# A change to a kernel

A Trainium2 kernel in Tile. Each change is traced through the code before it is run; then its result is given, and at the end why.

## The inputs

From the reference program:

~~~python
D_MODEL = 1024
BATCH = 1
SEQ = 1024
DEPTH = 1
DEC_BATCH = 8
DEC_SEQ = 1
PAST_LEN = 8192
PAGE_SIZE = 128
META = 16
CHUNK = 64
CONV_W = 4
M_HEADS = 4
M_DK = 128
M_DV = 256
G_HEADS = 8
G_DK = 128
G_DV = 128
M_QK = M_HEADS * M_DK
M_V = M_HEADS * M_DV
G_QK = G_HEADS * G_DK
G_V = G_HEADS * G_DV
D_MIX = M_V + G_V
CONV_CH = 2 * G_QK + G_V
IN_SIZES = (M_QK, M_QK, M_V, M_V, M_V, M_HEADS, M_HEADS, G_QK, G_QK, G_V, G_V, G_HEADS, G_HEADS)
IN_COLS = sum(IN_SIZES)
IN_SPLITS = tuple(int(s) for s in np.cumsum(IN_SIZES)[:-1])
EPS = 1e-6
kernel_name = "hymba_mlstm_gdn_decoder_step"
_drawn_inputs = setup_inputs
def setup_inputs(seed: int = 0) -> dict:
    key = jax.random.key(seed)
    ks = jax.random.split(key, 20)
    nrm = jax.random.normal
    dt = jnp.exp(jax.random.uniform(ks[17], (DEPTH, G_HEADS), minval=np.log(1e-3), maxval=np.log(1e-1)))
    return {
        "x_prompt": nrm(ks[0], (BATCH, SEQ, D_MODEL), jnp.float32),
        "x_sample": nrm(ks[1], (DEC_BATCH, DEC_SEQ, D_MODEL), jnp.float32),
        "state_mlstm_C": 0.1 * nrm(ks[2], (DEPTH, DEC_BATCH, M_HEADS, M_DK, M_DV), jnp.float32),
        "state_mlstm_n": 0.5 * nrm(ks[3], (DEPTH, DEC_BATCH, M_HEADS, M_DK), jnp.float32),
        "state_mlstm_m": 0.5 * nrm(ks[4], (DEPTH, DEC_BATCH, M_HEADS), jnp.float32),
        "state_gdn_S": 0.1 * nrm(ks[5], (DEPTH, DEC_BATCH, G_HEADS, G_DK, G_DV), jnp.float32),
        "state_gdn_conv": nrm(ks[6], (DEPTH, DEC_BATCH, CONV_W - 1, CONV_CH), jnp.float32),
        "meta_tokens": nrm(ks[7], (META, D_MODEL), jnp.float32),
        "norm_w": 1.0 + 0.05 * nrm(ks[8], (DEPTH, D_MODEL), jnp.float32),
        "w_in": nrm(ks[9], (DEPTH, D_MODEL, IN_COLS), jnp.float32) * D_MODEL ** -0.5,
        "b_igate": -2.0 + 0.1 * nrm(ks[10], (DEPTH, M_HEADS), jnp.float32),
        "b_fgate": 3.0 + 0.5 * nrm(ks[11], (DEPTH, M_HEADS), jnp.float32),
        "w_mlstm_norm": 1.0 + 0.05 * nrm(ks[12], (DEPTH, M_V), jnp.float32),
        "conv_w": nrm(ks[13], (DEPTH, CONV_W, CONV_CH), jnp.float32) * CONV_W ** -0.5,
        "a_log": jnp.log(jax.random.uniform(ks[14], (DEPTH, G_HEADS), minval=1.0, maxval=16.0)),
        "dt_bias": dt + jnp.log(-jnp.expm1(-dt)),
        "w_gdn_norm": 1.0 + 0.05 * nrm(ks[15], (DEPTH, G_DV), jnp.float32),
        "w_out": nrm(ks[16], (DEPTH, D_MIX, D_MODEL), jnp.float32) * D_MIX ** -0.5,
        "final_norm_w": 1.0 + 0.05 * nrm(ks[18], (D_MODEL,), jnp.float32),
    }
def setup_inputs(seed=0):
    import zlib
    import numpy as np
    out = dict(_drawn_inputs(seed))
    spreads = {}
    factors = {'w_mlstm_norm': 5.292, 'w_gdn_norm': 2.735}
    for name, (base, spread) in spreads.items():
        noise = np.random.default_rng([zlib.crc32(name.encode()), seed]).standard_normal(out[name].shape)
        drawn = base * np.exp(spread * noise) if base else spread * noise
        out[name] = __import__('jax').numpy.asarray(drawn.astype(out[name].dtype))
    for name, factor in factors.items():
        out[name] = (out[name] * factor).astype(out[name].dtype)
    return out
~~~

## The kernel

This version passes the check below. Parts that the changes do not touch are left out, as marked.

~~~python
from bisect import bisect_right
from contextlib import ExitStack
import numpy as np
import concourse.bacc as bacc
import concourse.bass as bass
import concourse.tile as tile
from concourse import mybir
from concourse._compat import with_exitstack
from concourse.bass_utils import run_bass_kernel_spmd
F32 = mybir.dt.float32
F32R = mybir.dt.float32r
I32 = mybir.dt.int32
# ... lines 13 to 15 left out
DRAM = bass.MemoryType.DRAM
P = 128
D = 1024
KT = D // P
META = 16
SEQ = 1024
NS = 8
TP = META + SEQ
NT = TP + NS
MH, GH = 4, 8
# ... lines 26 to 48 left out
class Plan:
# ... lines 50 to 53 left out
        self.done, self.place, self.read = {}, {}, {}
# ... lines 55 to 64 left out
    def split(self, t, size, old=None):
        pitch = t.ap[0][0] if old is not None else 1 << 40
        self.parts[t.tensor.name] = pitch, size
        if old:
            for i in range(pitch // size + 1):
                self.read[t.tensor.name, i] = self.read.get(old, 0.0)
# ... lines 71 to 146 left out
        if any(self.key(x) in self.psum for x in (*ins, out)):
# ... lines 148 to 150 left out
        self.read[t.tensor.name] = self.old[t.tensor.name] = self.read.get(old, 0.0) + self.LAT
# ... lines 152 to 159 left out
    def room(self, tag, bufs):
        names = self.banks.get(tag)
        return self.last.get(names[-bufs], (0.0, ""))[0] + self.LAT if names else 0.0
    def add(self, gen, wait=0.45):
        self.threads.append([gen, 0.0, wait])
# ... lines 165 to 207 left out
class Ring:
    def __init__(self, plan, make, bufs):
        self.plan, self.make, self.idle, self.names = plan, make, list(range(bufs)), {}
    def can(self, k=1):
        return len(self.idle) >= k
    def get(self, *args):
        i = self.idle.pop(0)
        t = self.make(i, *args)
        self.old, self.names[i] = self.names.get(i), t.tensor.name
        self.plan.follow(t, self.old)
        return i, t
    def free(self, i):
        self.idle.append(i)
# ... lines 221 to 223 left out
ISPLIT = (8, 10, 12)
RISE = (4, 6, 3)
# ... lines 226 to 231 stand in the diff
        t += [QG + P * h, KG + P * h, VG + P * h]
    for h in range(MH):
# ... lines 234 to 238 left out
def chunk(c):
    return (0, META) if c == 0 else (META + P * (c - 1), P)
@with_exitstack
def hymba_kernel(ctx: ExitStack, tc: tile.TileContext, a: dict, o: dict):
    nc = tc.nc
    plan = Plan()
    dve, act, pool, pe = (
        Engine(plan, n, e) for n, e in (("dve", nc.vector), ("act", nc.scalar), ("pool", nc.gpsimd), ("pe", nc.tensor)))
    sp = Engine(plan, "sp", nc.sync)
    ctx.enter_context(tc.manual_schedule())
    cp = ctx.enter_context(tc.tile_pool(name="cp", bufs=1))
    dr = ctx.enter_context(tc.tile_pool(name="dr", bufs=1, space=DRAM))
    ps = ctx.enter_context(tc.tile_pool(name="ps", bufs=4, space=PSUM))
# ... lines 252 to 256 left out
    def room(tag):
        return plan.room(tag, BANKS[tag])
    def pst(name):
        return bank("s", name)
    def pst2(name):
        return bank("k", name)
    ident = cp.tile([P, P], F32, name="ident")
# ... lines 264 to 277 left out
    wp = ctx.enter_context(tc.tile_pool(name="wp", bufs=2))
    wrs = []
    def load_w(src, name, wr=None):
# ... lines 281 to 286 left out
        def split(ks, part, eng=dve):
            if not hl:
                hl.extend(wp.tile([P, KT, P], F32R, tag=f"w{i}", name=f"w{i}{name}") for i in "hl")
            wh, wl = hl
            if part == 0:
                act.copy(wh[:, ks], wr[:, ks])
            else:
                eng.tensor_tensor(out=wl[:, ks], in0=wr[:, ks], in1=wh[:, ks].bitcast(F32), op=ALU.subtract)
# ... lines 295 to 302 left out
    def project(name, block, b, hl, evac, need=None, end=None, apart=False):
        (c0, n), (wh, wl) = block, hl
        ks = [i for i in range(NCH) if chunk(i)[0] < c0 + n and sum(chunk(i)) > c0]
        yield lambda: all(("xc", i) in done for i in ks)
        yield max(xdone[i] for i in ks)
# ... lines 308 to 317 left out
    def flush():
        while ready():
            need, evac, end = evacq.pop(0)
# ... lines 321 to 324 left out
    def late_evacs():
        while not (("x",) in done and not evacq):
            yield lambda: ready() or ("x",) in done and not evacq
            flush()
# ... lines 329 to 341 left out
    gp = ctx.enter_context(tc.tile_pool(name="gp", bufs=1))
# ... lines 343 to 356 left out
    wk = ctx.enter_context(tc.tile_pool(name="wk", bufs=2))
    ebuf = []
    for i in range(2):
        ebuf.append(gp.tile([P, 8, P], F32, name=f"ebuf{i}"))
    db = gp.tile([P, 8, P], F32, name="db")
    wa = gp.tile([P, 4, P], F32, name="wa")
    wb = gp.tile([P, 4, P], F32, name="wb")
    hst = gp.tile([P, GH + MH, 8], F32, name="hst")
    rsg = [(gp.tile([P, 1, 8], F32, name=f"rsm{h}"), 0) for h in range(MH)]
    rsg += [(gp.tile([P, GH, 8], F32, name="rsg"), h) for h in range(1)]
    rsg += [(rsg[MH][0], h) for h in range(1, GH)]
    rst = gp.tile([P, GH, 8], F32, name="rst")
# ... lines 369 to 371 left out
    h_d = dr.tile([2 * MH + GH, P, D], F32, name="h_d")
    hs = gp.tile([P, 16, NS], F32, name="hs")
    def w(tag, shape, name, bufs=2):
# ... lines 375 to 381 left out
        return Ring(plan, lambda i, shape, name, dt=F32: wk.tile([P] + shape, dt, tag=tags[i], name=name, bufs=1), bufs)
    r_cr = ring("cr", 6)
    r_kq, r_v, r_gm, r_N = ring("kq", 3), ring("v", 4), ring("gm", 3), ring("N", 2)
    done = set()
    def has(*key):
        return lambda: key in done
# ... lines 388 to 450 left out
        for _ in range(n):
# ... lines 452 to 492 left out
        for part, eng in ((0, act), (1, dve)):
# ... lines 494 to 605 left out
        C = gtile("C", [NCH, 16])
# ... lines 607 to 699 left out
    convs, tails = [], []
# ... lines 701 to 735 left out
    def in_turn(queue):
        for _ in range(3 * 3 * GH + 2 * (len(BLOCKS_FIRST) - len(BLOCKS_ALL))):
            yield lambda: queue
            yield from queue.pop(0)
    def gdn_jobs(h):
        tiles = []
# ... lines 742 to 747 left out
        for part in (1, 2, 0):
# ... lines 749 to 755 left out
        for c0, c1 in ((0, 3), (3, 6), (6, 9)):
# ... lines 757 to 764 left out
    hd = {}
# ... lines 766 to 769 left out
        hd[h] = dict(gm=gm, gi=gi)
# ... lines 771 to 773 left out
        gm, kq = hd[h]["gm"], hd[h, "P"][0]
        ni, N = r_N.get([NCH, P], f"N{h}")
        kap = w("kap", [4, NCH], f"kap{h}", bufs=4)
        hd[h].update(N=N, ni=ni, kap=kap)
# ... lines 778 to 815 left out
        hd[h].update(nd=nd, ed=ed)
# ... lines 817 to 874 left out
        for k, (rows, pt) in enumerate(pairs("W", n_, second, db, first, 32)):
# ... lines 876 to 878 left out
        for k, (rows, pt) in enumerate(pairs("E1", wa_, at, eb, second, 0)):
# ... lines 880 to 897 left out
    def gdn_chain(h):
        yield lambda: ("M", h) in done and ("P", h, 0) in done
        q_ = hd[h]
        (kq, v, ki, vi), gm, kap, em0, eb = hd[h, "P"], q_["gm"], q_["kap"], q_["em0"], ebuf[h % 2]
# ... lines 902 to 904 left out
        def prepare(c):
            c0, T = chunk(c)
            kc, qc = kq[:, 0, c0 : c0 + T], kq[:, 1, c0 : c0 + T]
            tp, sk, pm = pst(f"tp{h}_{c}"), None, None
# ... lines 909 to 925 left out
        for c in range(NCH):
            c0, T = chunk(c)
            kc, qc = kq[:, 0, c0 : c0 + T], kq[:, 1, c0 : c0 + T]
            kt, vt, pm, tp, sk = pre.pop(c)
# ... lines 930 to 972 left out
    srow = gp.tile([P, 4 * P], F32, name="srow")
# ... lines 974 to 976 left out
    def query_squares(h):
        q = hd[h, "P"][0][:, 1, META:TP]
        for i in range(4):
            yield "act"
            sq, turned = srow[:, 0 : 2 * P], srow[:, 2 * P : 4 * P]
# ... lines 982 to 984 left out
            dve.transpose(turned, sq)
            dve.tensor_reduce(squares[:, h, 8 * i : 8 * i + 8], turned.rearrange("p (b d) -> p b d", d=32), mybir.AxisListType.X, ALU.add)
        done.add(("Q", h))
    def query_norms():
        yield squares
        yield room("k")
        pt = pst2("qsum")
        pe.matmul(pt[:, 0 : 32 * GH], fold, squares.rearrange("p h b -> p (h b)"), start=True, stop=True)
        yield pt
        for r in range(4):
# ... lines 995 to 1003 stand in the diff
            blocks = o_.rearrange("p (c b j) -> p b c j", c=8, b=4)[:, b]
# ... lines 1005 to 1013 stand in the diff
            ki, kq = hd["m", h][0]
            plan.join(kq)
            yield hst
            rs = rsg[h][0][:, 0]
            pool.tensor_tensor(out=rs, in0=hst[:, h, :], in1=mhalf, op=ALU.pow)
            yield rs
            for c in range(8):
                yield "act"
                o_ = kq[:, :, META + P * c : META + P * c + P]
# ... lines 1023 to 1041 stand in the diff
        sp.dma_start(cs, a["s_conv"])
        yield cs
        act.copy(cn[:, :, :, 0:2], cs[:, :, :, 1:3])
        act.copy(cn[:, :, :, 2], usam)
        sp.dma_start(o["s_conv"], cn)
        u = w("sx", [3, 24, NS], "su", bufs=1)
        cwv = cw.rearrange("p (j t) -> p j t", t=4)
        def tap(t):
# ... lines 1050 to 1055 stand in the diff
        r_gm.free(gi1)
# ... lines 1057 to 1062 stand in the diff
        dve.tensor_tensor(out=sqs[:, 2], in0=k, in1=q, op=ALU.mult)
        yield sqs
        yield room("k")
        pt = pst2("ssum")
        pe.matmul(pt[:, 0 : 3 * 64], ones, sqs[:, 0:3].rearrange("p a h b -> p (a h b)"), start=True, stop=True)
# ... lines 1068 to 1074 stand in the diff
        dve.tensor_tensor(out=kn[:, :, 1], in0=q, in1=r[:, 3], op=ALU.mult)
        knf = kn.rearrange("p h i b -> p (h i b)")
# ... lines 1077 to 1079 left out
        eg = sgb[:, :, 20:28].rearrange("p b h -> p h b")
        vb_d = dr.tile([64, P], F32, name="vb_d")
# ... lines 1082 to 1089 stand in the diff
        for h in range(0, GH, 2):
            for x in (*sb, kn):
                yield x
            yield room("k")
            at = pst2(f"sA{h}")
            for i in range(2):
                for b in range(NS):
                    g, j = divmod(b, 4)
                    g = P * (g + 2 * i)
                    pe.matmul(at[32 * j : 32 * j + 32, g : g + P], knf[:, 16 * h : 16 * h + 32], sb[i][:, b, :], start=True, stop=True)
            for i in range(2):
                pool.tensor_tensor(out=sb[i], in0=sb[i], in1=eg[:, h + i].unsqueeze(2).to_broadcast([P, NS, P]), op=ALU.mult)
            yield at
            for i in range(2):
                act.copy(srow[:, 256 * i : 256 * i + 256], at[:, 256 * i : 256 * i + 256])
            yield srow
            yield room("k")
            turned = pst2(f"sT{h}")
# ... lines 1108 to 1110 left out
            for i in range(2):
                hi = h + i
# ... lines 1113 to 1120 left out
                dve.tensor_tensor(out=sn[:, 4, hi], in0=sn[:, 4, hi], in1=sn[:, 5, hi], op=ALU.add)
            yield sn
            yield room("k")
            vp = pst2(f"svt{h}")
            pe.transpose(vp[0 : 2 * NS, 0:P], sn[:, 3, h : h + 2].rearrange("p h b -> p (h b)"), ident)
            vsb = wk.tile([2 * NS, P], F32, tag="vsb", name=f"vsb{h}")
            act.copy(vsb, vp[0 : 2 * NS, 0:P])
            sp.dma_start(vb_d[8 * h : 8 * h + 16], vsb)
            for i in range(2):
                sp.dma_start(vbs[i], vb_d[8 * (h + i) : 8 * (h + i) + 8].partition_broadcast(P))
            for i in range(2):
                hi, s_, vb = h + i, sb[i], vbs[i]
                yield s_
                yield vb
                for b in range(NS):
                    if b % 2 == 0:
                        yield "dve"
                    dve.scalar_tensor_tensor(out=s_[:, b], in0=vb[:, b], scalar=kn[:, hi, 0, b : b + 1], in1=s_[:, b], op0=ALU.mult, op1=ALU.add)
                yield s_, 0.3
                sp.dma_start(o["s_S"][hi], s_)
            if h + 2 < GH:
                yield plan.read[sb[0].tensor.name]
                sp.dma_start(sb[0], a["s_S"][h + 2])
            if h + 2 < GH:
                yield plan.read[sb[1].tensor.name]
                sp.dma_start(sb[1], a["s_S"][h + 3])
        r_gm.free(gi)
        op_ = sn[:, 4]
        dve.tensor_tensor(out=sn[:, 0], in0=op_, in1=op_, op=ALU.mult)
        yield sn, 2.5
# ... lines 1151 to 1168 stand in the diff
            sc = MDK ** -0.5 if part == 1 else 1.0
            def evac(pt, c0, n):
                m = min(c0 + n, TP) - c0
                act.activation(d[:, c0 : c0 + m], pt[:, 0:m], AF.Copy, scale=sc)
# ... lines 1173 to 1187 stand in the diff
        gi, ew = r_gm.get([NCH, P], f"mgm{h}")
        ni, wq = r_N.get([NCH, P], f"mwq{h}")
        sp.dma_start(ew, rows_d[1, NCH * (8 + h) : NCH * (9 + h)].partition_broadcast(P))
# ... lines 1191 to 1202 left out
        yield has("mQ", h)
        kq = hd["m", h][0][1]
        yield kq
        qt = wq[:, 1:NCH, :].rearrange("p c t -> p (c t)")
        for c in range(0, SEQ, 512):
            pool.tensor_tensor(out=qt[:, c : c + 512], in0=qt[:, c : c + 512], in1=kq[:, 1, META + c : META + c + 512], op=ALU.mult)
# ... lines 1209 to 1218 stand in the diff
        def prepare(c):
            c0, T = chunk(c)
# ... lines 1221 to 1235 stand in the diff
                dve.tensor_tensor(out=pm, in0=up[:, 3 * P : 4 * P], in1=ew[:, c, :], op=ALU.mult)
            pre[c] = kt, va, pm, up
# ... lines 1238 to 1241 left out
        for c in range(NCH):
            T = chunk(c)[1]
            kt, va, pm, up = pre.pop(c)
            pe.matmul(up[:, 0:257], kt[0:T], va[0:T, 0:257], start=True, stop=True)
            if c > 0:
                nm = pst(f"mnm{h}_{c}")
                pe.matmul(nm[:, 0:257], wq[:, c, :], Cc[:, 0:257], start=True, stop=False)
                pe.matmul(nm[:, 0:257], pm, va[:, 0:257], start=False, stop=True)
            Cn = w("C", [258], f"C{h}_{c}")
# ... lines 1251 to 1289 left out
    def mlstm_sample():
# ... lines 1291 to 1294 left out
        decb = sgb[:, :, 0:4].rearrange("p b h -> p h b")
# ... lines 1296 to 1302 left out
        pt = pst2("msum")
# ... lines 1304 to 1306 left out
        dve.tensor_tensor(out=t[:, 3], in0=p2[:, 1], in1=decb, op=ALU.mult)
# ... lines 1308 to 1311 left out
        kw = t[:, 5]
        dve.tensor_tensor(out=kw, in0=k, in1=wsb, op=ALU.mult)
        dve.tensor_tensor(out=t[:, 6], in0=n0, in1=decb, op=ALU.mult)
        dve.tensor_tensor(out=t[:, 6], in0=t[:, 6], in1=kw, op=ALU.add)
        sp.dma_start(o["s_n"], t[:, 6])
        qf = q.rearrange("p h b -> p (h b)")
        vb_d = dr.tile([MH, 2, NS, P], F32, name="mvb_d")
        num = t[:, 8:10]
        sb = (db, ebuf[0])
        for i in range(2):
            sp.dma_start(sb[i], a["s_C"][0, i])
        for h in range(MH):
            yield room("k")
            vp = pst2(f"mvt{h}")
            vsb = wk.tile([2 * NS, P], F32, tag="vsb", name=f"mvsb{h}")
            for i in range(2):
                pe.transpose(vp[0:NS, P * i : P * i + P], msam[:, 2 + i, h], ident)
            act.copy(vsb[0:NS], vp[0:NS, 0:P])
            sp.dma_start(vb_d[h, 0], vsb[0:NS])
            vsb = wk.tile([2 * NS, P], F32, tag="vsb", name=f"mvsc{h}")
            act.copy(vsb[0:NS], vp[0:NS, P : 2 * P])
            sp.dma_start(vb_d[h, 1], vsb[0:NS])
            for x in sb:
                yield x
            yield room("k")
            qt = pst2(f"mqc{h}")
            for i in range(2):
                for b in range(NS):
                    g, j = divmod(b, 4)
                    g = P * (g + 2 * i)
                    pe.matmul(qt[32 * j : 32 * j + 32, g : g + P], qf, sb[i][:, b, :], start=True, stop=True)
            for i in range(2):
                pool.tensor_tensor(out=sb[i], in0=sb[i], in1=decb[:, h].unsqueeze(2).to_broadcast([P, NS, P]), op=ALU.mult)
            vb = ebuf[1]
            sp.dma_start(vb, vb_d[h, 0].partition_broadcast(P))
# ... lines 1347 to 1364 stand in the diff
                    if b % 2 == 0:
                        yield "dve"
                    dve.scalar_tensor_tensor(out=s_[:, b], in0=vb[:, b], scalar=kw[:, h, b : b + 1], in1=s_[:, b], op0=ALU.mult, op1=ALU.add)
                yield s_, 0.3
# ... lines 1369 to 1374 stand in the diff
        dve.tensor_tensor(out=t[:, 10:12], in0=num, in1=num, op=ALU.mult)
        yield t
        ms = pst2("mms")
        for i in range(2):
            pe.matmul(ms[:, 0:32], ones, t[:, 10 + i].rearrange("p h b -> p (h b)"), start=i == 0, stop=i == 1)
# ... lines 1380 to 1386 stand in the diff
    NO = SEQ + NS
    HALF = SEQ // 2
# ... lines 1389 to 1392 left out
    y_d = dr.tile([GH, P, SEQ], F32, name="y_d")
    s_d = dr.tile([GH, P, HALF], F32, name="s_d")
    c_d = dr.tile([GH, P, 5, HALF], F32, name="c_d")
    for t, size in ((y_d, P * SEQ), (s_d, P * HALF), (c_d, 5 * P * HALF)):
        plan.split(t, size)
    slots = {}
    def slot(k):
        if k not in slots:
            r, n = (r_kq, 2) if k < 6 else (r_N, 1)
# ... lines 1402 to 1407 left out
    def gate(kt_, wcol):
# ... lines 1409 to 1414 left out
        hi, ht = r_gm.get([8, P], f"ht{kt_}")
# ... lines 1416 to 1427 left out
        for a_ in range(4):
            yield "dve"
            to = y[:, 0:SEQ].rearrange("p (c a i) -> p a c i", c=8, a=4)[:, a_]
# ... lines 1431 to 1464 left out
    def silu_evac(name, g, to=None):
        def evac(pt, c0, n):
            d = slice(c0 - META, c0 - META + n)
            ti, th = r_cr.get([354], f"th{name}_{c0}")
# ... lines 1469 to 1475 left out
    def z_job(h):
        def store(i, g, d):
            yield g
            if d.stop == NO:
                act.activation(gs[:, 8 + h, :], g[:, SEQ - d.start :], AF.Copy, scale=wgh)
                d = slice(d.start, SEQ)
                done.add(("z", h))
            sp.dma_start(g_d[h][:, d], g[:, 0 : d.stop - d.start])
            r_cr.free(i)
        def evac(pt, c0, n):
            i, g = r_cr.get([354], f"z{h}_{c0}")
# ... lines 1487 to 1489 left out
            plan.add(store(i, g, slice(c0 - META, c0 - META + n)))
        return dict(
            src=a["wt"][40 + h], name=f"z{h}", blocks=BLOCKS_GATE, need=r_cr.can, cond=None, evac=lambda: evac, end=None)
    def head_norms():
# ... lines 1494 to 1503 stand in the diff
            yield plan.read[t.tensor.name]
            sp.dma_start(t, o_d[h])
            yield rsg[MH + h][0]
            yield t
            for c in range(8):
# ... lines 1509 to 1516 stand in the diff
    def gate_jobs():
        def tile_(key, name):
            hd[key] = r_v.get([NO], name)
            return hd[key][1]
        for j in range(2 * MH):
            def evac_o(j=j):
                to = tile_(("to", j), f"to{j}")
                plan.add(gate(j, wmq[:, j : j + 1]))
                def evac(pt, c0, n):
                    d = slice(c0 - META, c0 - META + n)
                    act.activation(to[:, d], pt[:, 0:n], AF.Tanh, scale=0.5)
                return evac
            def end_z(j=j):
                r_v.free(hd["to", j][0])
                done.add(("zm", j))
            yield dict(src=a["wt"][48 + 2 * j], name=f"o{j}", blocks=BLOCKS_GATE, cond=r_v.can, evac=evac_o, end=None)
            yield dict(
                src=a["wt"][49 + 2 * j], name=f"zm{j}", blocks=BLOCKS_GATE, need=r_cr.can, cond=r_v.can,
                evac=lambda j=j: silu_evac(f"zm{j}", tile_(("mg", j), f"mg{j}"), hd["to", j][1]), end=end_z)
    ADD, SUB = ALU.add, ALU.subtract
    PRODUCTS = (
# ... lines 1538 to 1547 left out
    fwb = db.rearrange("p a b -> p (a b)")
    junk = wa.rearrange("p a b -> p (a b)")
# ... lines 1550 to 1569 stand in the diff
            plan.split(t, D, old.tensor.name)
            plan.war.add(t.tensor.name)
            region.extend(t[:, D * i : D * i + D] for i in range(8))
        done.add(("region",))
        yield from region[0:10]
    def weight_loads():
        where = places()
        for q in [((r, 1), i) for i in range(NI) for r in range(2)] + [((r, 0), i) for r in range(2) for i in range(NI)]:
            for t in where:
                if hasattr(t, "tensor"):
                    break
                yield t
            (r, c), i = q
            if c == 0:
                yield has("used", r, (2 - r) * i)
            raw[q] = t.rearrange("p (k c) -> p k c", k=2)
            sp.dma_start(raw[q], a["wo"][r, c, i])
            if len(raw) % 2 == 0:
                yield None
        done.add(("raw",))
    def pair(n):
        if n < DEEP:
            pairs.append([wp.tile([P, D], F32R, tag=f"w{i}", name=f"ow{i}{n}") if n < 2 else r_v.get([D], f"ow{i}{n}", F32R)[1] for i in "hl"])
            plan.war.update(t.tensor.name for t in pairs[n])
        return [t.rearrange("p (k c) -> p k c", k=2) for t in pairs[n % DEEP]]
    def right_sums():
        n, users = 0, []
        for p, ((b1, b2, op), _) in enumerate(PRODUCTS):
            for i in range(NI):
                yield lambda: (b1, i) in raw and (b2 is None or (b2, i) in raw)
                if b2 is None:
                    sources[n] = raw[b1, i]
                else:
# ... lines 1603 to 1610 stand in the diff
                        pool.tensor_tensor(out=src, in0=raw[b1, i], in1=raw[b2, i], op=op)
                    for k in range(2 if p >= 4 else 0):
                        yield "dve"
                        dve.tensor_tensor(out=src[:, k], in0=raw[b1, i][:, k], in1=raw[b2, i][:, k], op=op)
                    sources[n] = src
                    users.append(n)
                n += 1
    def right_splits():
        for n in range(NP * NI):
            yield lambda: n in sources
            yield has("item", n - (2 if n < 2 else DEEP))
            if n == 2:
                yield has("x")
                yield lambda: r_v.can(2)
            yield sources[n]
            wh, wl = pair(n)
            for k in range(2):
                act.copy(wh[:, k], sources[n][:, k])
            for k in range(2):
                dve.tensor_tensor(out=wl[:, k], in0=sources[n][:, k], in1=wh[:, k].bitcast(F32), op=ALU.subtract)
            right[n] = wh, wl
    def left_loads():
        for p in range(1, NP):
            t, c = LEFT[p]
            for k in range(8):
                yield lambda: ("used", p - 1, k) in done and (p == 1 or ("y", k) in done)
                sp.dma_start(slots[k][1].bitcast(F32), t[k] if c is None else t[k, :, c])
                done.add(("left", p, k))
    def left_splits():
        for p in range(1, NP):
            for k in range(8):
                yield has("left", p, k)
                high, low = slots[k]
                yield low
                yield "act"
                act.copy(high, low.bitcast(F32))
                yield high
                yield "dve"
                dve.tensor_tensor(out=low, in0=low.bitcast(F32), in1=high.bitcast(F32), op=ALU.subtract)
                done.add(("parts", p, k))
    def out_products():
        for p in range(NP):
# ... lines 1653 to 1657 left out
            for k, t in steps:
# ... lines 1659 to 1661 left out
                yield wl
                yield has("parts", p, k) if p else lambda: ("y", 8 + k) in done
                yield slots[k][1]
                if k == 0:
                    tag = "s" if p % 2 else "k" if t < 2 else "pj"
                    if p > 1:
                        yield has("drain", p - 2, t)
                    if p == 3:
                        yield has("ops")
                    yield room(tag)
                    banks.append(bank(tag, f"op{p}_{t}"))
                for x, (l, r) in enumerate(((0, wh), (0, wl), (1, wh))):
# ... lines 1674 to 1678 left out
                if k == 7:
                    plan.add(drain(p, t, banks[t]))
                yield None
    def drain(p, t, pt):
        to = PRODUCTS[p][1]
        yield lambda: all(("xr", c, h, t) in done for c, h, _ in to) and (p == 0 or ("drain", p - 1, t) in done)
        for c, h, op in to:
# ... lines 1686 to 1688 left out
        done.add(("drain", p, t))
# ... lines 1690 to 1693 left out
        part = x_[:, HALF * h : HALF * h + HALF]
# ... lines 1695 to 1698 left out
        act.activation(junk, part, AF.Square, accum_out=st[:, last : last + 1])
# ... lines 1700 to 1730 left out
    def residual():
        yield has("region")
        for h in (1, 0):
            for t in range(4):
                yield has("used", 2 - h, t - (t > 1) if h else t)
                for c in range(2):
                    if h:
                        n = 2 * t + c
                        if n < 3:
                            x_ = region[(10, 11, 14)[n]]
                        else:
                            r = r_v if n < 5 else r_gm
                            yield lambda: len(pairs) == DEEP and r.can() and (n < 5 or ("y", 7) in done)
                            x_ = r.get([D], f"xr{c}_{t}")[1]
                            plan.split(x_, HALF, r.old)
                        xr[c, t] = x_
                    q0, hs_ = HALF * c + P * t, slice(HALF * h, HALF * h + HALF)
                    sp.dma_start(xr[c, t][:, hs_], a["x_p"][q0 : q0 + P, hs_])
                    done.add(("xr", c, h, t))
        xs_ = region[15][0:NS]
        sp.dma_start(xs_, a["x_s"])
        xr["s"] = xs_
        yield has("product", 3)
        sp.dma_start(fwb, a["final_w"].partition_broadcast(P))
        done.add(("fw",))
    def sample_rows():
# ... lines 1757 to 1761 left out
        yield lambda: "s" in xr and ("drain", 1, 3) in done
# ... lines 1763 to 1765 left out
        for h in range(2):
# ... lines 1767 to 1774 left out
            for j in range(4):
                part = x_[:, HALF * h : HALF * h + HALF]
# ... lines 1777 to 1790 left out
    def filler():
# ... lines 1792 to 1799 left out
        def loads(force=False):
            def split(j):
                if j not in whole or force or j == 0:
                    return j in whole
                low = loaded[j][0][1].tensor.name
                return pieces[0] >= whole[j] + 2 and plan.clock["pe"] >= plan.done[low][0] + LOADW
# ... lines 1806 to 1848 left out
    def chains():
        for h in range(GH):
            yield from gdn_chain(h)
        for h in range(MH):
            yield from mlstm_chain(h)
    def weights():
        for h in range(MH):
            yield from mlstm_weights(h)
    def samples():
        yield from gdn_sample()
        yield from mlstm_sample()
    def each(step):
        for h in range(GH):
            yield from step(h)
    plan.add(x_first())
    for i in range(5, NCH):
        plan.add(x_prep(i))
# ... lines 1866 to 1872 stand in the diff
_OUTS = {
    "y_p": (SEQ, D), "y_s": (NS, D), "p_C": (MH, P, 256), "p_n": (P, MH), "p_m": (1, MH), "p_S": (GH, P, P),
    "p_conv": (P, 24, 3), "s_C": (MH, 2, P, NS, P), "s_n": (P, MH, NS), "s_m": (NS, MH), "s_S": (GH, P, NS, P),
    "s_conv": (P, 24, NS, 3),
}
def layouts(inp):
# ... lines 1879 to 1881 left out
    def wtile(c0):
        return w_in[:, c0 : c0 + P].reshape(KT, P, P).transpose(1, 0, 2)
# ... lines 1884 to 1934 left out
~~~

## The check

Each version is built for the chip and then run in the instruction-level simulator with its race detector on. The run must end, and the outputs must be finite and agree with the reference within bounds. A version can fail by a data race, a semaphore race, a deadlock, NaN or inf, wrong values, a read of memory that it has not written, or a refusal by the build. The simulator fills memory that was never written with NaN and refuses most reads of bytes that still belong to an earlier tile. Tile gives a tile its slot at its first write; tiles of one tag take their slots in the order in which the code first writes them, while other ready work may be reordered; a deadlock over slots is found when the kernel is built. The race detector takes semaphore waits and drains, with what follows from them, as order. Queue order serves between TensorE's matmuls and transposes, except in the row-tile case below; on another engine it does not order a compute instruction's write after an earlier compute instruction's read, whatever the distance. It also counts as data races, when nothing orders them, two engines on one PSUM bank and 32-partition quadrant, reads included; two matmuls from different row tiles of one tiling mode into one bank and quadrant; and two Pool instructions in which different Q7 cores both read or both write the same 16 partitions, the cores being counted from each operand's start partition. A wait on an engine's compute instruction covers its earlier compute instructions. Most reads of SBUF or PSUM bytes last written under another tensor's name are refused, padding included.

## Change 1, to the kernel above

~~~diff
--- before.py
+++ after.py
@@ -226,6 +226,7 @@
 MERGE = 0.5
 SAMPLE = 1.5
 ZS = (1, 2, 2, 1, 0, 1, 1, 0)
+ORDERS = ((2, 3, 0, 1), (0, 1, 2, 3), (2, 3, 0, 1), (2, 3, 0, 1))
 def weight_tiles():
     t = []
     for h in range(GH):
@@ -995,9 +996,10 @@
             rows = slice(32 * r, 32 * r + 32)
             part = pt[rows, 0 : 32 * GH].rearrange("p (h c r) -> p h c r", h=GH, r=4)[:, :, :, r]
             dve.scalar_tensor_tensor(out=hst[rows, MH : MH + GH, :], in0=part, scalar=EPS * MDK, in1=hst[rows, MH : MH + GH, :], op0=ALU.mult, op1=ALU.add)
-    def store(k, o_):
+    def store(place, o_):
         yield r_gm.can
-        ti, turn = r_gm.get([D], f"turn{k}")
+        turns[0] += 1
+        ti, turn = r_gm.get([D], f"turn{turns[0]}")
         yield plan.read[turn.tensor.name]
         for b in range(4):
             yield "dve"
@@ -1005,9 +1007,9 @@
             dve.transpose(turn[:, 256 * b : 256 * b + 256].rearrange("p (c i) -> p c i", c=8), blocks)
         yield turn
         for a_ in range(4):
-            sp.dma_start(h_d[k].rearrange("(b j) (a x) -> a j b x", b=4, a=4)[a_], turn[32 * a_ : 32 * a_ + 32].rearrange("p (b x) -> p b x", b=4))
+            sp.dma_start(place.rearrange("(b j) (a x) -> a j b x", b=4, a=4)[a_], turn[32 * a_ : 32 * a_ + 32].rearrange("p (b x) -> p b x", b=4))
         r_gm.free(ti)
-        done.add(("H", k))
+    turns = [0]
     def stores():
         for h in range(MH):
             yield has("mC", h)
@@ -1023,19 +1025,21 @@
                 act.activation(o_, o_, AF.Copy, scale=rs[:, c : c + 1])
             yield kq
             for i in range(2):
-                yield from store(2 * h + i, kq[:, i, META:TP])
+                yield from store(h_d[2 * h + i], kq[:, i, META:TP])
+                done.add(("H", 2 * h + i))
             r_kq.free(ki)
     def rsqrt_wide(y, x, t):
         dve.tensor_scalar(y.bitcast(I32), x.bitcast(I32), -0.5, float(0x5F3759DF), op0=ALU.mult, op1=ALU.add)
         for _ in range(3):
+            yield "dve"
             dve.tensor_tensor(out=t, in0=y, in1=y, op=ALU.mult)
             dve.tensor_tensor(out=t, in0=t, in1=x, op=ALU.mult)
+            yield "dve"
             dve.tensor_scalar(t, t, -0.5, 1.5, op0=ALU.mult, op1=ALU.add)
             dve.tensor_tensor(out=y, in0=y, in1=t, op=ALU.mult)
     def gdn_sample():
-        yield has("C", GH - 1)
+        yield lambda: ("I", GH - 1) in done and ("P", GH - 1, 0) in done and r_gm.can(2)
         sp.dma_start(o["p_conv"], pcv)
-        yield lambda: r_gm.can(2)
         gi0, cs = r_gm.get([24 * NS * 3], "scs")
         gi1, cn = r_gm.get([24 * NS * 3], "scn")
         cs, cn = (x.rearrange("p (j b t) -> p j b t", j=24, b=NS) for x in (cs, cn))
@@ -1050,6 +1054,7 @@
             return cwv[:, :, t : t + 1].to_broadcast([P, 24, NS])
         dve.tensor_tensor(out=u[:, 0], in0=cs[:, :, :, 0], in1=tap(0), op=ALU.mult)
         for t, src in ((1, cs[:, :, :, 1]), (2, cs[:, :, :, 2]), (3, usam)):
+            yield "dve"
             dve.tensor_tensor(out=u[:, 1], in0=src, in1=tap(t), op=ALU.mult)
             dve.tensor_tensor(out=u[:, 0], in0=u[:, 0], in1=u[:, 1], op=ALU.add)
         r_gm.free(gi0)
@@ -1057,6 +1062,7 @@
         act.activation(u[:, 1], u[:, 0], AF.Tanh, scale=0.5)
         dve.scalar_tensor_tensor(out=u[:, 2], in0=u[:, 1], scalar=1.0, in1=u[:, 0], op0=ALU.add, op1=ALU.mult)
         q, k, vv = (u[:, 2, 8 * i : 8 * i + 8, :] for i in range(3))
+        yield lambda: ("M", GH - 1) in done and ("C", GH - 2) in done
         sqs = wa.rearrange("p a b -> p (a b)")[:, 0:384].rearrange("p (a h b) -> p a h b", a=6, h=8)
         dve.tensor_tensor(out=sqs[:, 0], in0=k, in1=k, op=ALU.mult)
         dve.tensor_tensor(out=sqs[:, 1], in0=q, in1=q, op=ALU.mult)
@@ -1068,7 +1074,7 @@
         pt3 = pt[:, 0:192].rearrange("p (a h b) -> p a h b", a=3, h=8)
         r = wb.rearrange("p a b -> p (a b)")[:, 0:384].rearrange("p (a h b) -> p a h b", a=6, h=8)
         dve.tensor_scalar(r[:, 0:2], pt3[:, 0:2], 4 * EPS, None, op0=ALU.add)
-        rsqrt_wide(r[:, 2:4], r[:, 0:2], r[:, 4:6])
+        yield from rsqrt_wide(r[:, 2:4], r[:, 0:2], r[:, 4:6])
         dve.tensor_scalar(r[:, 3], r[:, 3], MDK ** -0.5, None, op0=ALU.mult)
         kn = w("skn", [8, 2, NS], "skn", bufs=1)
         dve.tensor_tensor(out=kn[:, :, 0], in0=k, in1=r[:, 2], op=ALU.mult)
@@ -1082,8 +1088,9 @@
         sn = sqs
         sb = (db, ebuf[0])
         for i in range(2):
+            yield plan.read[sb[i].tensor.name]
             sp.dma_start(sb[i], a["s_S"][i])
-        yield r_gm.can
+        yield lambda: ("C", GH - 1) in done and r_gm.can()
         gi, vb = r_gm.get([NS, P], "svb")
         yield plan.read[vb.tensor.name]
         vbs = ebuf[1], vb
@@ -1151,18 +1158,17 @@
         pt2 = pst2("sosum")
         pe.matmul(pt2[:, 0:64], ones, sn[:, 0].rearrange("p h b -> p (h b)"), start=True, stop=True)
         dve.tensor_scalar(sn[:, 1], pt2[:, 0:64].rearrange("p (h b) -> p h b", h=8), 1.0 / P, EPS, op0=ALU.mult, op1=ALU.add)
-        rsqrt_wide(sn[:, 2], sn[:, 1], sn[:, 0])
+        yield from rsqrt_wide(sn[:, 2], sn[:, 1], sn[:, 0])
         dve.tensor_tensor(out=hs[:, 8:16, :], in0=op_, in1=sn[:, 2], op=ALU.mult)
     msam = gp.tile([P, 4, MH, NS], F32, name="msam")
     def mlstm_jobs(h):
-        tiles = []
+        tiles = hd["m", h] = {}
         def dst(part):
-            if not tiles:
-                tiles.append(r_kq.get([2, TP], f"mkq{h}"))
             if part > 1:
-                tiles.append(r_v.get([TP], f"mv{h}_{part}"))
-                return tiles[-1][1]
-            hd["m", h] = tiles
+                tiles[part] = r_v.get([TP], f"mv{h}_{part}")
+                return tiles[part][1]
+            if 0 not in tiles:
+                tiles[0] = r_kq.get([2, TP], f"mkq{h}")
             return tiles[0][1][:, 1 - part, :]
         def evac_(part):
             d = dst(part)
@@ -1173,15 +1179,32 @@
                 if m < n:
                     act.activation(msam[:, part, h, :], pt[:, m:n], AF.Copy, scale=sc)
             return evac
-        for part in range(4):
+        order = ORDERS[h]
+        def end(part):
+            if part > 1:
+                plan.add(values(h, part))
+            elif part == 0:
+                done.add(("mQ", h))
+            if part == order[-1]:
+                done.add(("mP", h))
+        for n, part in enumerate(order):
             yield dict(
                 src=a["wt"][24 + 4 * h + part], name=f"m{h}_{part}", blocks=BLOCKS_ALL if part else BLOCKS_GATE,
-                cond=r_kq.can if part == 0 else r_v.can if part > 1 else None,
-                evac=lambda part=part: evac_(part),
-                end=(lambda: done.add(("mP", h))) if part == 3 else (lambda: done.add(("mQ", h))) if part == 0 else None)
+                cond=r_v.can if part > 1 else r_kq.can if not {0, 1} & set(order[:n]) else None,
+                evac=lambda part=part: evac_(part), end=lambda part=part: end(part))
+    def values(h, part):
+        v = hd["m", h][part][1]
+        yield v
+        place = v_d[2 * h + part - 2]
+        yield from store(place, v[:, META:TP])
+        yield place, 0.5
+        sp.dma_start(v[:, META:TP], place)
+        done.add(("mV", h, part))
+    v_d = dr.tile([2 * MH, P, D], F32, name="v_d")
+    plan.split(v_d, P * D)
     vas = [gp.tile([P, 258], F32, name=f"va{i}") for i in range(2)]
     def mlstm_weights(h):
-        yield lambda: ("mgates",) in done and ("I", GH - 1) in done
+        yield lambda: ("mgates",) in done and ("I" if h == 0 else "C", GH - 1) in done
         if h == 0:
             r_gm.idle += [3, 4]
         yield lambda: r_gm.can() and r_N.can()
@@ -1209,10 +1232,11 @@
         done.add(("mW", h))
         hd["w", h] = gi, ew, ni, wq
     def mlstm_chain(h):
-        yield lambda: ("mP", h) in done and ("mW", h) in done
-        (ki, kq), (v0i, v0), (v1i, v1) = hd["m", h]
+        yield lambda: all(k in done for k in (("mP", h), ("mW", h), ("mV", h, 2), ("mV", h, 3)))
+        (ki, kq), (v0i, v0), (v1i, v1) = (hd["m", h][k] for k in (0, 2, 3))
         gi, ew, ni, wq = hd["w", h]
-        yield v1
+        yield v0, 0.5
+        yield v1, 0.5
         yield wq
         plan.split(kq, P)
         pre = {}
@@ -1221,15 +1245,21 @@
             kc, qc = kq[:, 0, c0 : c0 + T], kq[:, 1, c0 : c0 + T]
             tp = pst(f"mtp{h}_{c}")
             pe.transpose(tp[0:T, 0:P], kc, ident)
-            for i, v_ in enumerate((v0, v1)):
-                pe.transpose(tp[0:T, P + P * i : 2 * P + P * i], v_[:, c0 : c0 + T], ident)
+            if c == 0:
+                for i, v_ in enumerate((v0, v1)):
+                    pe.transpose(tp[0:T, P + P * i : 2 * P + P * i], v_[:, c0 : c0 + T], ident)
             up = pst(f"mup{h}_{c}")
             if c > 0:
                 pe.matmul(up[:, 3 * P : 4 * P], kc, qc, start=True, stop=True)
             kt = w("kt", [P], f"mkt{h}_{c}")
             act.activation(kt[0:T], tp[0:T, 0:P], AF.Copy, scale=ws[0:T, c, h : h + 1])
             va = vas[c % 2]
-            act.copy(va[0:T, 0:256], tp[0:T, P : 3 * P])
+            if c == 0:
+                act.copy(va[0:T, 0:256], tp[0:T, P : 3 * P])
+            else:
+                for i, v_ in enumerate((v0, v1)):
+                    rows = v_[:, META:TP].rearrange("p (a c i) -> p c a i", a=4, c=8)[:, c - 1]
+                    act.copy(va[:, P * i : P * i + P].rearrange("p (a i) -> p a i", a=4), rows)
             pm = None
             if c > 0:
                 pm = w("pm", [P], f"mpm{h}_{c}")
@@ -1347,18 +1377,8 @@
             yield qt
             for i in range(2):
                 act.copy(srow[:, 256 * i : 256 * i + 256], qt[:, 256 * i : 256 * i + 256])
-            yield srow
-            yield room("k")
-            turned = pst2(f"mqT{h}")
-            for g in range(4):
-                pe.transpose(turned[:, P * g : P * g + P], srow[:, P * g : P * g + P], ident)
-            yield turned
             for i in range(2):
                 s_ = sb[i]
-                qc = turned[:, 256 * i + 8 * h : 256 * i + 8 * h + 33 * NS - 32 : 33]
-                dve.tensor_tensor(out=num[:, i, h], in0=qc, in1=decb[:, h], op=ALU.mult)
-                dve.tensor_tensor(out=t[:, 7, h], in0=t[:, 2, h], in1=msam[:, 2 + i, h], op=ALU.mult)
-                dve.tensor_tensor(out=num[:, i, h], in0=num[:, i, h], in1=t[:, 7, h], op=ALU.add)
                 yield s_
                 yield vb
                 for b in range(NS):
@@ -1369,6 +1389,18 @@
                 if i == 0:
                     sp.dma_start(vb, vb_d[h, 1].partition_broadcast(P))
                 sp.dma_start(o["s_C"][h, i], s_)
+                if h == MH - 1:
+                    done.add(("stored", i))
+            yield room("k")
+            turned = pst2(f"mqT{h}")
+            for g in range(4):
+                pe.transpose(turned[:, P * g : P * g + P], srow[:, P * g : P * g + P], ident)
+            yield turned
+            for i in range(2):
+                qc = turned[:, 256 * i + 8 * h : 256 * i + 8 * h + 33 * NS - 32 : 33]
+                dve.tensor_tensor(out=num[:, i, h], in0=qc, in1=decb[:, h], op=ALU.mult)
+                dve.tensor_tensor(out=t[:, 7, h], in0=t[:, 2, h], in1=msam[:, 2 + i, h], op=ALU.mult)
+                dve.tensor_tensor(out=num[:, i, h], in0=num[:, i, h], in1=t[:, 7, h], op=ALU.add)
             for i in range(2 if h + 1 < MH else 0):
                 yield plan.read[sb[i].tensor.name]
                 sp.dma_start(sb[i], a["s_C"][h + 1, i])
@@ -1380,7 +1412,7 @@
         dve.tensor_scalar(t[:, 4], t[:, 4], EPS, None, op0=ALU.mult)
         dve.scalar_tensor_tensor(
             out=t[:, 4], in0=ms[:, 0:32].rearrange("p (h b) -> p h b", h=MH), scalar=1.0 / 256, in1=t[:, 4], op0=ALU.mult, op1=ALU.add)
-        rsqrt_wide(t[:, 12], t[:, 4], t[:, 13])
+        yield from rsqrt_wide(t[:, 12], t[:, 4], t[:, 13])
         for i in range(2):
             dve.tensor_tensor(out=hs[:, i : 8 : 2, :], in0=num[:, i], in1=t[:, 12], op=ALU.mult)
         done.add(("samples",))
@@ -1494,10 +1526,10 @@
         yield lambda: all(("C", h) in done for h in range(GH))
         yield from query_norms()
         yield hst
-        rsqrt_wide(rsg[MH][0], hst[:, MH : MH + GH], rst)
+        yield from rsqrt_wide(rsg[MH][0], hst[:, MH : MH + GH], rst)
         for h in range(GH):
             done.add(("rs", MH + h))
-    def turns():
+    def gdn_rows():
         for h in range(GH):
             yield lambda: ("rs", MH + h) in done and ("I", GH - 1) in done and r_gm.can()
             ti, t = r_gm.get([8, P], f"o{h}")
@@ -1509,8 +1541,9 @@
                 yield "act"
                 act.activation(t[:, c], t[:, c], AF.Copy, scale=rsg[MH + h][0][:, rsg[MH + h][1], c : c + 1])
             yield t
-            yield from store(8 + h, t.rearrange("p c t -> p (c t)"))
+            yield from store(h_d[8 + h], t.rearrange("p c t -> p (c t)"))
             r_gm.free(ti)
+            done.add(("H", 8 + h))
     def gdn_gates():
         for h in range(GH):
             yield from gate(8 + h, wgh)
@@ -1550,20 +1583,21 @@
     raw, right, sources, xr, region, pairs = {}, {}, {}, {}, [], []
     DEEP = 3
     def places():
-        yield has("samples")
-        for e in ebuf:
-            yield e.rearrange("p a b -> p (a b)")
         for i in range(2):
             yield has("split", i)
             t = wp.tile([P, 2 * HALF], F32, tag="wr", name=f"wout{i}")
             plan.read[t.tensor.name] = plan.read.get(wrs[-2], 0.0)
             wrs.append(t.tensor.name)
+            yield plan.read[t.tensor.name]
             yield t
         yield lambda: all(("y", k) in done for k in (5, *range(8, 16))) and r_gm.can(2)
         for i in range(2):
             t = r_gm.get([D], f"wout{2 + i}")[1]
             yield plan.read[t.tensor.name]
             yield t
+        yield has("samples")
+        for e in ebuf:
+            yield e.rearrange("p a b -> p (a b)")
         yield has("x")
         for tag, old in (("xh", xht), ("xl", xlt)):
             t = xp.tile([P, 32 * 264], F32, tag=tag, name=f"region{tag}")
@@ -1603,8 +1637,7 @@
                     yield raw[b1, i]
                     yield raw[b2, i]
                     yield lambda: n < 1 or users[-1 if n < 2 else -2] in right
-                    if n == 2:
-                        yield has("region")
+                    yield has("stored", 0) if n < 2 else has("region") if n == 2 else None
                     t = fwb if n < 2 else region[12 + len(users) % 2]
                     src = t.rearrange("p (k c) -> p k c", k=2)
                     if p < 4:
@@ -1866,7 +1899,7 @@
     plan.add(gates())
     plan.add(settings())
     plan.add(chains(), 0.3)
-    for t in (late_evacs(), each(gdn_merge), each(gdn_inverse), each(gdn_prep), each(gdn_decay), in_turn(tails), in_turn(convs), head_norms(), stores(), weights(), turns(), gdn_gates(), weight_loads(), right_sums(), right_splits(), left_loads(), left_splits(), residual(), sample_rows()):
+    for t in (late_evacs(), each(gdn_merge), each(gdn_inverse), each(gdn_prep), each(gdn_decay), in_turn(tails), in_turn(convs), head_norms(), stores(), weights(), gdn_rows(), gdn_gates(), weight_loads(), right_sums(), right_splits(), left_loads(), left_splits(), residual(), sample_rows()):
         plan.add(t)
     plan.add(samples(), SAMPLE)
     plan.run(filler())
~~~

### Trace

**Step 1. Hunks in order.**
- `ORDERS`: per-head order of the mLSTM projections.
- `store(place, o_)`: takes a DRAM view; names come from `turns[0]`; `stores` and `gdn_rows` now mark `("H", k)` themselves.
- `rsqrt_wide`: becomes a generator.
- `gdn_sample`: starts after `("I", 7)` and `("P", 7, 0)`, with later waits on M, C6 and C7; touches `wa`, `wb`, `db`, `ebuf`, ring `gm`, tag `k`.
- `mlstm_jobs`: `tiles` becomes a dict; `values` sends v through the new `v_d`.
- `mlstm_weights`, `mlstm_chain`: new waits; `va` is filled from SBUF when c > 0.
- `mlstm_sample`: the query transposes move after the state update; `("stored", i)` is added.
- `head_norms`, `gdn_rows`: calls and a rename.
- `places`: `wr` and `gm` slots now come before `ebuf`; `right_sums` waits for `("stored", 0)`.

**Step 2. Generator calls.** A bare call to the new `rsqrt_wide` would do nothing. The four callers (r, sn, t, rsg) all read `yield from rsqrt_wide(...)`. The scratch operands are unchanged.

**Step 3. Does the round trip give the layout the chain reads?** In `store`, token 128c+32b+j of feature 32a+i sits at `o_[32a+i, c, b, j]`. The 32×32 transpose gives `turn[32a+j, 256b+32c+i]`. The DMA view `"(b j) (a x) -> a j b x"` puts it at `place[32b+j, 256a+32c+i]`. `values` loads that into `v[:, META:TP]`: partition is the token in its chunk, column is (a, c, i). The chain takes `rearrange("p (a c i) -> p c a i", a=4, c=8)[:, c - 1]`.
- Chunk 1: columns 256a+0..31, tokens 0..127 after META.
- Chunk 4: columns 256a+96..127.
- Chunk 8: columns 256a+224..255.

The destination `va[:, P*i:...]` as (a i) is 4×32, column 32a+i. This equals the old transpose. For chunk 0, columns 0..15 of v are never overwritten, so they still hold features by token, and the two PE transposes remain under `if c == 0`.

**Step 4. Order around `v_d`.** The load overwrites v after the DVE transposes read it, and it reads DRAM after four stores. The code issues the transposes, then the stores, then `yield place, 0.5`, then the load. The Trainium skill says DMAs on one queue are not ordered by it and a completion wait is needed. Tile derives that wait from the accesses to the `v_d` tile and to v, issued in that order. The chain is not issued before `("mV", h, 2)` and `("mV", h, 3)`. All 128 rows and 1024 columns are written (4 a × 32 j × 4 b × 256 x), so nothing unwritten is read. `plan.split(v_d, P * D)` has the form used for `y_d`.

**Step 5. Job order.** Head 0 runs 2, 3, 0, 1. Parts 2 and 3 ask `r_v.can`. At part 0 the preceding set is {2, 3}, so `r_kq.can` is asked; at part 1 it contains 0, so None. Head 1 runs 0, 1, 2, 3: kq first, None, then `r_v.can` twice. `tiles[0]` exists before `("mQ", h)`, so `hd["m", h][0][1]` in `mlstm_weights` is kq, and `stores` reads the same pair. `("mP", h)` is marked at the end of the last part in either order. Weights are indexed by part, so reordering does not mix them.

**Step 6. Can the rings lock?** `values` needs a `gm` slot while `mlstm_weights` may hold two for mgm, the second ones limited by two `r_N` slots. `gdn_rows` holds one while asking for another; svb holds one until the GDN sample ends, needing no value tile. With five slots after `r_gm.idle += [3, 4]`, two mgm and one `gdn_rows` slot leave two once svb and a gate slot return, so a `turn` is obtainable. `places` keeps two only after y 5 and y 8..15, by which time `gdn_rows` has finished and head 2 is through; three remain. `gdn_sample` frees both early slots with no wait on a chain in between. For `r_v`, heads 0 and 1 fill four; head 2 waits for head 0's chain, whose four parts are already queued before it.

**Step 7. Early sample buffers.** `wa` and `wb` are merge scratch; the writes follow `("M", GH - 1)`. `ebuf[0]` belongs to even heads, last 6, and `("C", GH - 2)` precedes its load. `ebuf[1]` belongs to head 7 and becomes vbs after `("C", GH - 1)`. `srow` is filled after that point, as earlier. Whether the chain's unprinted lines touch `wa` cannot be seen. Nor can the writers of `usam` and `pcv`; the printed gate is `("P", GH - 1, 0)`, and part 0 is last in `(1, 2, 0)`.

**Step 8. PSUM bank ssum.** The new yields inside `rsqrt_wide` may stand before a read of `pt3[:, 2]` in unprinted lines. Could other threads reuse that bank first? Merges and inverses have passed, `qsum` needs every C, and out_products come far later. `out_products` opens two `k` banks per product (`t < 2`), so `k` has at least two. One possible `qsum` does not take ssum's.

**Step 9. mLSTM sample.** `srow` is kept across the update and not rewritten before the next head. `num` for head 3 is done before `t[:, 10:12]` reads it. The removed `yield srow` only paced issue; the data dependency remains.

**Step 10. Output weights.** `db` is now written by `right_sums` possibly before `("samples",)`; `has("stored", 0)` comes after the last read of `db` is issued. Could `junk` (`wa`) be overwritten while the sample still uses it? A drain needs k up to 7, hence all four i of a block; the load order alternates r, so the third i is the fifth load, an `ebuf` place behind `has("samples")`. The count is 2+2+2+10 = 16 places for 16 loads. The meaning of `("split", i)` is unprinted, but it still gates the `wr` tiles, and `has("item", ...)` gates the weight pairs.

**Step 11. Legality.** The new `va` copy is ScalarE, SBUF to SBUF, fp32, partitions from dim 0, 4×32 elements each side. `v_d` is DRAM, so SBUF does not grow.

**Step 12. Weighing.** No fault follows from the printed lines. The riskiest new access is the reload of v from `v_d`; `yield place, 0.5` issued after all four stores, with the tracked dependency, closes it, and the index algebra agrees. What remains is hidden lines about early starts. The forecast is a pass.

Verdict before the run: it passes the check (chance of passing: 74 in 100).

### Result

The version deadlocked.

~~~text
DeadlockException: Deadlock detected!
Tile mms_13144 (needed by I-13145, InstMatmult from kernel.py::43) is waiting for a slot of tag 'k' of pool 'ps' (bufs=2); all of that tag's slots are held by op0_0_13090, op0_1_13100.
If the tiles on a line above must be live at the same time, raise bufs= for their tag or give some of them another tag.
  line 1964, in kernel: build(nc, {k: v.shape for k, v in arrays.items()})
  line 1959, in build: with tile.TileContext(nc, schedule_with_timeline_sim=True) as tc:
~~~

## Trying a fix

The message says that `mms` needs one of the two slots of tag `k` and that `op0_0` and `op0_1` hold both. `places` now yields two `wr` and two `gm` tiles before `has("samples")`. They take i = 0 and 1 of both r, so the first items reach `right` and product 0 opens its two `k` banks. Each bank stays live until k = 7, whose weights come from i = 3. Already i = 2 is the fifth load, in `ebuf`, behind `("samples",)`. That mark follows `mms`, so the circle closes. The reordering in `places` set it off. Product 0 must not open a bank before the samples end. A wait in `right_splits` supplies this and covers `mqT` too, while loads and the first sum into `fwb` stay early.

~~~diff
--- before.py
+++ after.py
@@ -1652,4 +1652,5 @@
         for n in range(NP * NI):
             yield lambda: n in sources
+            yield has("samples")
             yield has("item", n - (2 if n < 2 else DEEP))
             if n == 2:
~~~

No entry of `right` exists before `("samples",)`, so `op0_0` and `op0_1` are written after `mms` and every other sample bank of tag `k`, as in the passing kernel. `gdn_sample` and `mlstm_sample`, which lead to `("samples",)`, wait for nothing in `right`, so the new wait adds no circle. The four early loads and the early write of `db` remain. The main risk is a race or stale value elsewhere in the change, hidden because the build stopped first; left-out lines leave that open. Chance of passing: 77 in 100.

The patched version passed the check.

The run confirms that the cycle is gone; the patched version was not run on a chip. The patch cures the fault but adds more order than needed. The splits use SBUF only, and product 0 has to wait only until `mms` has its bank, not for all of `("samples",)`. Their overlap with the end of the samples is given up. That the first sum goes into `fwb` is a guess: the entries of `PRODUCTS` are left out.

## Why change 1 failed

When products hold every slot of a tag across their k loops, none of their remaining inputs may depend on work that still needs a later bank of that tag. The message gives the rule of slots held by live tiles; the path through the loads comes from the code. A `yield room("k")` before the late request would not help, since the holders cannot finish. Before the change, `places` began with `has("samples")`, so no product could start while the samples still needed a bank.

On a chip. The build stops while the instructions are being ordered, so no program exists and nothing reaches a chip.

The trace in hindsight. Step 8's "out_products come far later" holds for `ssum`, the only bank it asked about: the first sums wait for `("stored", 0)`, which is set in head 3 of the mLSTM sample. It does not hold for `mms`, which comes after that mark. Step 8's "two `k` banks per product" is also too wide: odd products take tag `s`.

Step 10 held the missing half. It found the fifth load "behind `has("samples")`" and that `right_sums` may start early, but asked only about `db` and `junk`, not which PSUM banks stay open meanwhile. Its counts, the fifth load and 16 places, recount correctly.

Step 6 looked for locks only among the SBUF rings. Step 9 went through the end of the sample without visiting `ms = pst2("mms")`, the last `k` request before `("samples",)`.

The printed code showed the path of the circle: the tag choice in `out_products`, the drain wait only for `p > 1`, and the reordered `places`. That `k` has no third slot is told by the message, since the lines that set `BANKS` are left out, as are those that set the order of `steps`. Step 12's "No fault follows from the printed lines" passed over that path, and its "What remains is hidden lines about early starts" is false. The pass of the patched version bears out the rest of the change only under this check.

To carry over. When a change lets a consumer start before the wait that used to precede all its inputs, list the PSUM slots it holds while waiting for its remaining inputs. Then check whether the work those inputs wait for still needs a slot of the same tag, and whether the held slots leave one for it.
